# A change to a kernel

A Trainium2 kernel in raw Bass. Each change is traced through the code before it is run; then its result is given, and at the end why.

## The inputs

From the reference program:

~~~python
D_MODEL = 1024
BATCH = 1
SEQ = 256
DEPTH = 1
NSA_WIDTH = D_MODEL // 2
POOL_WIDTH = D_MODEL // 4
SGU_WIDTH = D_MODEL // 4
MIX_WIDTH = NSA_WIDTH + POOL_WIDTH + SGU_WIDTH
NSA_HEADS = 8
NSA_KV_GROUPS = 2
HEADS_PER_GROUP = NSA_HEADS // NSA_KV_GROUPS
HEAD_DIM = NSA_WIDTH // NSA_HEADS
KV_WIDTH = NSA_KV_GROUPS * HEAD_DIM
GATE_WIDTH = NSA_HEADS * 3
CMP_STRIDE = 16
CMP_LEN = 2 * CMP_STRIDE
CMP_HIDDEN = 2 * HEAD_DIM
SEL_BLOCK = 64
SEL_TOPK = 16
N_LOCAL_SEL = 2
SEL_RATIO = SEL_BLOCK // CMP_STRIDE
SEL_AGG = (1.0, 2.0, 2.0, 2.0, 1.0)
FORCE_SCORE = 1e9
WINDOW = 512
Q_BLOCK = 128
REL_BUCKETS = 32
REL_MAX_DIST = 1024
POOL_WINDOWS = (2, 4, 8, 16)
POOL_GROUPS = len(POOL_WINDOWS)
POOL_CH = POOL_WIDTH // POOL_GROUPS
SGU_GROUPS = 4
SGU_CH = SGU_WIDTH // SGU_GROUPS
SGU_CHUNK = 128
IN_WIDTHS = (NSA_WIDTH, KV_WIDTH, KV_WIDTH, KV_WIDTH, KV_WIDTH, KV_WIDTH, KV_WIDTH,
             GATE_WIDTH, POOL_WIDTH, SGU_WIDTH, SGU_WIDTH)
MEM_LEN = 256
def setup_inputs(seed=0):
    out = dict(first_inputs(seed))
    for name, value in second_inputs(seed + 1).items():
        if name != "x":
            out[name + "_2"] = value
    return out
def setup_inputs(seed=0):
    import zlib
    import numpy as np
    out = dict(_drawn_inputs(seed))
    spreads = {}
    factors = {'cmp_b1': 8.0,
     'cmp_b2': 8.0,
     'sgu_norm_b': 8.0,
     'conv_b': 6.864,
     'mlstm_head_norm_w_2': 7.432}
    for name, (base, spread) in spreads.items():
        noise = np.random.default_rng([zlib.crc32(name.encode()), seed]).standard_normal(out[name].shape)
        drawn = base * np.exp(spread * noise) if base else spread * noise
        out[name] = __import__('jax').numpy.asarray(drawn.astype(out[name].dtype))
    for name, factor in factors.items():
        out[name] = (out[name] * factor).astype(out[name].dtype)
    return out
~~~

## The kernel

This version passes the check below. Parts that the changes do not touch are left out, as marked.

~~~python
from contextlib import ExitStack
import concourse.bass as bass
from concourse import mybir
F32 = mybir.dt.float32
F32R = mybir.dt.float32r
ALU = mybir.AluOpType
ACT = mybir.ActivationFunctionType
AX = mybir.AxisListType
P = 128
S = 256
META = 16
T = META + S
D = 1024
KT = D // P
HEADS, GROUPS, HD = 8, 2, 64
# ... lines 16 to 19 left out
E_TILES = 16
# ... lines 21 to 28 left out
SLOTS = 4
# ... lines 30 to 34 left out
CHUNK = {}
NCHUNKS = 0
for _name, _n in _LAYOUT:
    CHUNK[_name] = NCHUNKS
    NCHUNKS += _n
_TILES = dict(sgu_v=1, cmp=1, vsw=1, sgu_mix=1, pool_mix=2, mv=2, mv2=2, down=8, conv_out=8, lout=2, oz=8)
TILE = {}
_t = 0
for _name, _n in _LAYOUT:
    TILE[_name] = _t
# ... lines 45 to 56 left out
NORM_X, NORM_MEM, NORM_MIX, NORM_X1, NORM_MEMOUT, NORM_X2, NORM_FFN, NORM_H0, NORM_H1, NORM_FINAL = range(10)
# ... lines 58 to 61 left out
ACT_CONV = ACT_FFN + FFN_TILES
ACT_LSTM = ACT_CONV + E_TILES
SQ_H1, SQ_FINAL = 32, 40
EARLY = 3
# ... lines 66 to 75 left out
class Chain:
    def __init__(self, eng, sem):
        self.eng, self.sem, self.count = eng, sem, 0
        self.earlier = 0
    def begin_round(self, i, notes):
        self.earlier, self.body_end = notes * i, self.count + notes
    def end_rounds(self, rounds, notes):
        assert self.count == self.body_end
        self.earlier, self.count = 0, self.count + notes * (rounds - 1)
    def note(self, ins):
        ins.then_inc(self.sem, 1)
        self.count += 1
        return ins
    def wait(self):
        self.eng.wait_ge(self.sem, self.count + self.earlier)
# ... lines 91 to 93 left out
def build(nc, weights, x_in, mem_in, meta_in, params, final_gain, rel_bias, onehot, out, bias_rows):
    with ExitStack() as ctx:
# ... lines 96 to 102 left out
        w_hi = sb("w_hi", [P, SLOTS, D], F32R)
        w_lo = sb("w_lo", [P, SLOTS, D], F32R)
# ... lines 105 to 124 left out
        small = sb("small", [P, 160])
        AR = sb("AR", [P, 12200])
        def col(name, i=0, w=1):
            return cst[:, COL[name] + i:COL[name] + i + w]
        def ar(off, *dims):
            n = 1
            for d in dims:
                n *= d
            v = AR[:, off:off + n]
            if len(dims) == 1:
                return v
            if len(dims) == 2:
                return v.rearrange("p (a b) -> p a b", a=dims[0])
            if len(dims) == 3:
                return v.rearrange("p (a b c) -> p a b c", a=dims[0], b=dims[1])
            return v.rearrange("p (a b c d) -> p a b c d", a=dims[0], b=dims[1], c=dims[2])
# ... lines 141 to 161 left out
        KTm = ar(8448, KT, S)
# ... lines 163 to 166 left out
        mv = ar(11532, 2, 2)
        rs2 = ar(11536, 2)
# ... lines 169 to 175 stand in the diff
        final_row = ar(3584, D)
        scaled = ar(0, 2, 512)
# ... lines 178 to 181 left out
        vg = sqv[:, 512:1024].rearrange("p (a b) -> p a b", a=2)
# ... lines 183 to 210 left out
        def v_meta(h, rows=slice(0, META_ROWS)):
# ... lines 212 to 240 left out
        SC = psum("scores", 1024)
# ... lines 242 to 257 left out
        hi_ready, lo_ready, chunk_done = sem("hi_ready"), sem("lo_ready"), sem("chunk_done")
# ... lines 259 to 270 left out
        act_ready, act_hi, act_lo = sem("act_ready"), sem("act_hi"), sem("act_lo")
# ... lines 272 to 277 left out
        pool_padded, pool_diff, pool_mixed = sem("pool_padded"), sem("pool_diff"), sem("pool_mixed")
        sgu_gated, mix_hi, mix_lo, kc_zero = sem("sgu_gated"), sem("mix_hi"), sem("mix_lo"), sem("kc_zero")
# ... lines 280 to 282 left out
        scores, max_ready, exped, probs, turned, copied, outs = (
            sem("scores"), sem("max_ready"), sem("exped"), sem("probs"), sem("turned"), sem("copied"), sem("outs"))
# ... lines 285 to 297 left out
        row_loaded, half_done, half_squared, half_based, final_root, final_rstd, final_ready = (
            sem("row_loaded"), sem("half_done"), sem("half_squared"), sem("half_based"), sem("final_root"), sem("final_rstd"),
            [sem("final_ready0"), sem("final_ready1")])
        vec_steps, act_steps, pool_steps = sem("vec_steps"), sem("act_steps"), sem("pool_steps")
        def acc(t):
# ... lines 303 to 308 stand in the diff
            return wide_acc("up", r, S)
        def conv_acc(r):
            return wide_acc("conv_in", r, T)
        def wait_evacuated(eng, t, i=0):
            eng.wait_ge(evacuated[t % 2], t // 2 + 1 + 2 * i)
        def wait_chunk(eng, n, i=0):
            eng.wait_ge(chunk_done, n + 1 + 4 * i)
        def freed(ins, t):
            ins.then_inc(evacuated[t % 2], 1)
        def wait_y(eng, update):
            eng.wait_ge(y_ready, 7 * update + 7)
            wait_evacuated(eng, TILE[("w_out", "mo", "down")[update]] + KT - 1)
# ... lines 321 to 323 left out
        def a_hi(k, w=S):
            return AH[:, tile_cols(k, w)]
        def a_lo(k, w=S):
            return AL[:, tile_cols(k, w)]
        def wait_rstd(eng, e):
            eng.wait_ge(rstd_ready, (NORM_X, NORM_X1, NORM_X2, NORM_H0, NORM_H1).index(e) + 1)
# ... lines 330 to 347 left out
        def _(sp):
            def load(n, i=0):
                if n >= SLOTS:
                    sp.wait_ge(lo_ready, n - SLOTS + 1 + 4 * i)
# ... lines 352 to 368 left out
            first = SLOTS + 2
# ... lines 370 to 380 left out
        def _(pool):
            chain = Chain(pool, pool_steps)
            def sum_squares(ready, lo):
                ready(0)
                for m in range(1, KT - 1):
                    ready(m)
                    ins = nc.gpsimd.tensor_tensor(SS[:, lo:T], SQ[:, 0, lo:T] if m == 1 else SS[:, lo:T], SQ[:, m, lo:T], ALU.add)
# ... lines 388 to 456 left out
        def _(act):
# ... lines 458 to 463 left out
            def ahead(n, i=0):
                if n + AHEAD < NCHUNKS:
                    hi(n + AHEAD, i)
# ... lines 467 to 537 left out
            def swap(j, name):
                wait_evacuated(act, TILE[name])
                for a, b in ((0, HD), (HD, 0)):
                    nc.scalar.activation(kS[a:a + HD, j, :], kT[b:b + HD, j, :], ACT.Copy).then_inc(swapped, 1)
# ... lines 542 to 550 left out
            nc.scalar.activation(rstd_m[:, 0:S], spread_mem(), ACT.Copy).then_inc(mem_rstd, 1)
            act.wait_ge(cmp_hidden, 1)
            nc.scalar.activation(hk, OB[1][:, 0:32], ACT.Gelu_apprx_tanh, bias=col("cmp_b1", 0)).then_inc(cmp_copied, 1)
            act.wait_ge(hc_zero, 1)
            for r in range(4):
                nc.scalar.activation(hc[:, :, r, 0:NCMP], OB[0][:, 0:32].rearrange("p (g c) -> p g c", g=2)[:, :, 0:NCMP],
                                     ACT.Gelu_apprx_tanh, bias=col("cmp_b1", 1)).then_inc(cmp_copied, 1)
# ... lines 558 to 563 left out
            nc.scalar.activation(gT[0:24, :], gT[0:24, :], ACT.Exp, scale=-1.0).then_inc(gate_exp, 1)
            def out_hi(j):
                act.wait_ge(outs, j + 1)
                nc.scalar.activation(a_hi(j), OB[j % 2][:, 0:S], ACT.Copy).then_inc(act_hi, 1)
            def fill_act(h):
                if h == 0:
# ... lines 570 to 575 left out
                    freed(last, t)
                    act.wait_ge(cp_turned, 1)
                    nc.scalar.activation(PcT[:, :, :], OB[0][:, 0:512].rearrange("p (g t) -> p g t", g=2),
                                         ACT.Copy).then_inc(cp_copied, 1)
                if h == GELU_HEAD:
                    wait_evacuated(act, TILE["sgu_v"])
                    chain.wait()
                    nc.scalar.activation(vg[:, :, :], vg[:, :, :], ACT.Gelu_apprx_tanh).then_inc(sgu_gelu, 1)
# ... lines 584 to 589 stand in the diff
                    ahead(n)
                act.wait_ge(max_ready, h + 1)
# ... lines 592 to 597 left out
                chain.wait()
# ... lines 599 to 606 left out
                if h < HEADS - 1:
                    ahead(n + 1)
                if h >= 2 and h % 2 == 0:
                    out_hi(h // 2 - 1)
# ... lines 611 to 627 stand in the diff
                ahead(n)
                to_y(t, m, "g_mix_post", n, out_acc(m))
            def v_act(name, q):
# ... lines 631 to 633 left out
                freed(nc.scalar.activation(VM[:, 2 * h:2 * h + 2, :, :].rearrange("p r b c -> p b r c"),
                                           acc(t)[:, :].rearrange("p (b r c) -> p b r c", b=2, r=2), ACT.Copy), t)
# ... lines 636 to 659 left out
            def m_copy(h):
# ... lines 661 to 663 left out
                nc.scalar.activation(PTm[:, h % 2, :, :], PTB[:, (h % 2) * 512:(h % 2) * 512 + 512].rearrange("p (m t) -> p m t", m=2),
                                     ACT.Copy).then_inc(m_copied, 1)
            def m_hi(h):
                act.wait_ge(m_outs, h + 1)
                nc.scalar.activation(AH[:, EDGE + 2 * h * S:EDGE + (2 * h + 2) * S], OB[h % 2][:, :], ACT.Copy).then_inc(act_hi, 1)
# ... lines 669 to 696 left out
            ahead(CHUNK["up"] + 1)
            take_root(NORM_X2, S, loaded=True)
            ahead(CHUNK["up"] + 2)
            keep_rstd(NORM_X2, S)
            nc.scalar.activation(small[:, 157:158], eps_col, ACT.Gelu_apprx_tanh)
            taps = col("ffn_conv", 0, 176).rearrange("p (a b) -> p a b", b=8)
# ... lines 703 to 709 stand in the diff
                                         scale=taps[:, span(p + 2 * i, 1), 4 * v + 2]).then_inc(f_init, 1)
                    if hidden is not None:
                        (ffn_gelu, ffn_hidden)[v](p - 1, i, hidden)
# ... lines 713 to 715 left out
            def ffn_hidden(p, i, dst):
                act.wait_ge(act_ready, p + 1 + 2 * i)
                nc.scalar.activation(dst, Ft[:, p % 2, :], ACT.Copy).then_inc(act_hi, 1)
# ... lines 719 to 734 left out
            ahead(CHUNK["conv_in"])
            act.wait_ge(meta_loaded, 16)
            to_hi_and_square(0, 2, "g_conv")
# ... lines 738 to 756 stand in the diff
                ahead(n)
                ahead(n + 1)
                wait_evacuated(act, t)
                nc.scalar.activation(XH[:, m, EDGE:EDGE + T], XR[:, m, :], ACT.Copy, scale=col("g_mlstm", m)).then_inc(raw_hi, 1)
# ... lines 761 to 768 left out
            for m in range(KT):
                ahead(CHUNK["lq"] + m)
                if m == 0:
                    wait_evacuated(act, TILE["lgates"])
                    nc.scalar.activation(gx[0:36, :], gx[0:36, :], ACT.Identity, bias=col("gate_b")[0:36]).then_inc(g_raw, 1)
# ... lines 774 to 777 left out
            def decay(h):
# ... lines 779 to 784 left out
                rows = SC[:, 640:640 + S]
                nc.scalar.activation(Dl[0:META_ROWS, L_META], rows[0:META_ROWS, :], ACT.Exp,
                                     bias=acol[0:META_ROWS, 2, h:h + 1]).then_inc(l_decay, 1)
                nc.scalar.activation(Dl[:, L_FIRST], rows, ACT.Exp, bias=acol[:, 0, h:h + 1]).then_inc(l_decay, 1)
                nc.scalar.activation(Dl[:, L_SECOND], rows[:, P:S], ACT.Exp, bias=acol[:, 1, h:h + 1]).then_inc(l_decay, 1)
            def probs_hi(h):
# ... lines 791 to 793 left out
                nc.scalar.activation(PH[0:META_ROWS, L_META], PF[0:META_ROWS, L_META], ACT.Copy).then_inc(l_phi, 1)
                nc.scalar.activation(PH[:, S:L_PARTS], PF[:, S:L_PARTS], ACT.Copy).then_inc(l_phi, 1)
# ... lines 796 to 826 left out
            def l_hi(h):
                for v in range(4):
                    act.wait_ge(l_turned, 2 * h + v // 2 + 1)
                    nc.scalar.activation(l_out(AH, 4 * h + v), SC[:, v * S:(v + 1) * S], ACT.Copy,
                                         scale=col("head_norm", 4 * h + v)).then_inc(act_hi, 1)
            for h in range(LHEADS):
# ... lines 833 to 840 left out
                for half, q in ((1, 1), (1, 0), (0, 1), (0, 0)):
                    if half == 0:
                        act.wait_ge(l_den, h + 1)
                    nc.scalar.activation(so[:, q, half * S:(half + 1) * S], num_acc(q, half)[:, 0:S], ACT.Square,
                                         accum_out=ssq[:, 2 * half + q:2 * half + q + 1]).then_inc(l_squared, 1)
# ... lines 846 to 848 left out
                nc.scalar.activation(lroot, msq, ACT.Sqrt, bias=eps_col, scale=1.0 / 512).then_inc(l_root, 1)
# ... lines 850 to 863 left out
            def square_half(i):
                if i % 2 == 0:
                    act.wait_ge(half_done, i // 2 + 1)
                else:
                    wait_chunk(act, CHUNK["lout"] + 8 * (i // 2) + 7)
# ... lines 869 to 878 left out
            for b in range(2):
                chain.link(square_half(2 + b))
# ... lines 881 to 887 stand in the diff
        def _(pe):
            def sum_strips(src, w, start, stop, bank=OB[1]):
                w //= STRIPS
                for r in range(STRIPS):
                    last = nc.tensor.matmul(bank[r * STRIP:(r + 1) * STRIP, 0:w], ones_d[:, 0:STRIP], src[:, r * w:(r + 1) * w],
# ... lines 893 to 902 left out
            def stat_x(e, count, w):
                for k in range(KT):
                    if k % 2 == 0:
                        pe.wait_ge(sq_ready, KT * count + k + 2)
                    last = sum_strips(SQ[:, k, T - w:T], w, k == 0, k == KT - 1)
                last.then_inc(stat_ready, 1)
            def stat_sum(e, count, last_ready, w):
                pe.wait_ge(sum_ready, count)
# ... lines 911 to 913 left out
            def stat_y(e, count):
# ... lines 915 to 919 left out
                pe.wait_ge(sum_ready, count)
                add_tokens(SS, True, False)
                pe.wait_ge(last_sq, count)
# ... lines 923 to 932 left out
            def begin(n, t, first, i=0, depth=2):
                pe.wait_ge(lo_ready, n + 1 + 4 * i)
                if first and t >= depth:
                    pe.wait_ge(evacuated[t % 2], t // 2 - depth // 2 + 1 + 2 * i)
            def three(o, n, j, h, l, start, stop):
                s = n % SLOTS
                wh, wl = w_hi[:, s, j * P:(j + 1) * P], w_lo[:, s, j * P:(j + 1) * P]
                nc.tensor.matmul(o, wh, h, start=start, stop=False)
                nc.tensor.matmul(o, wh, l, start=False, stop=False)
                return nc.tensor.matmul(o, wl, h, start=False, stop=stop)
            def side_by_side(count, n, t, o, xh, xl, u):
                for c in range(count):
                    begin(n + c, t + c, True, depth=2 if c < 2 else 4)
                for first in range(0, KT, 2):
# ... lines 947 to 953 left out
                    for k in (first, first + 1):
                        cols = slice(k * P, (k + 1) * P)
                        pe.wait_ge(raw_lo, 8 * u + k + 1)
                        for c in range(count):
                            last = nc.tensor.matmul(o(c), w_hi[:, (n + c) % SLOTS, cols], xl(k), start=False, stop=(k == KT - 1))
                            if k == KT - 1:
                                last.then_inc(chunk_done, 1)
            def chunk(n, t, xh, xl, w, i=0, k0=0, nk=KT, total=KT, ready=None, order=None, between=None, o=None, depth=2):
                begin(n, t, k0 == 0, i, depth)
                o = acc(t)[:, 0:w] if o is None else o
                order = order or range(k0, k0 + nk)
                for k in order:
                    j = k - k0
                    if between and j == KT // 2:
                        between()
                    if ready:
# ... lines 970 to 979 stand in the diff
                    if second and b == 1:
                        second()
                    for k in range(KT):
                        if between and b == 0 and k == KT // 2:
# ... lines 984 to 991 stand in the diff
                return XH[:, k, EDGE:EDGE + T - META]
            def xl(k):
                return XL[:, k, EDGE:EDGE + T - META]
# ... lines 995 to 1007 left out
            def spread_x():
                pe.wait_ge(inverted, NORM_X + 1)
                for r in range(STRIPS):
                    nc.tensor.matmul(OB[0][r % 2 * 64:r % 2 * 64 + 64, S + r // 2:S + r // 2 + 1], root[:, 0:S // STRIPS],
# ... lines 1012 to 1019 stand in the diff
            chunk(CHUNK["kw"], TILE["kw"], xh, xl, S, depth=4)
            chunk(*query(0), xh, xl, S, depth=4)
            pe.wait_ge(mem_sq, 1)
            for k in range(KT):
                last = sum_strips(KTm[:, k, :], S, k == 0, k == KT - 1, PTB)
            last.then_inc(stat_ready, 1)
            pe.wait_ge(cmp_in, 1)
            for c in range(2):
# ... lines 1028 to 1030 left out
                for k in range(KT):
                    j, cols = KT * c + k, slice(k * P, (k + 1) * P)
                    rows = slice(2048 + 64 * j, 2048 + 64 * (j + 1))
# ... lines 1034 to 1036 left out
                last.then_inc(chunk_done, 2)
# ... lines 1038 to 1090 left out
            def qk(h):
# ... lines 1092 to 1100 left out
                for b in range(2):
                    for c in range(2):
                        rows = slice(c * HD, (c + 1) * HD)
# ... lines 1104 to 1119 left out
            def pv(h):
# ... lines 1121 to 1125 left out
                if r == 0 and j >= 2:
                    pe.wait_ge(act_lo, j - 1)
# ... lines 1128 to 1141 left out
            for h in range(HEADS):
# ... lines 1143 to 1145 left out
                elif h < HEADS - 1:
# ... lines 1147 to 1158 left out
                    chunk(CHUNK[name] + c, TILE[name] + c, *x, S)
                    pv(h - 1)
                    chunk(CHUNK[name] + c + 1, TILE[name] + c + 1, *x, S)
# ... lines 1162 to 1171 stand in the diff
            pool_products()
            pv(HEADS - 1)
# ... lines 1174 to 1191 stand in the diff
            def raw_ready(u):
                return lambda k: pe.wait_ge(raw_lo, 8 * u + k + 1)
# ... lines 1194 to 1213 left out
            def m_pv(h):
# ... lines 1215 to 1217 left out
                if h >= 2:
                    pe.wait_ge(act_lo, ACT_MEM + h - 1)
# ... lines 1220 to 1361 left out
            def rows_product(n, o, x, j, b, last, first=False):
                w = n % SLOTS
                hi, lo = (p(j)[:, b * P:(b + 1) * P] for p in x)
                c = slice((j % 2) * 512, (j % 2 + 1) * 512)
                nc.tensor.matmul(o, hi, w_hi[:, w, c], start=first, stop=False)
                nc.tensor.matmul(o, hi, w_lo[:, w, c], start=False, stop=False)
                return nc.tensor.matmul(o, lo, w_hi[:, w, c], start=False, stop=last)
            def rows_chunk(n, c, o, t=None):
                pe.wait_ge(lo_ready, n + 1)
# ... lines 1371 to 1376 left out
                last.then_inc(chunk_done, 1)
            for h in range(LHEADS):
                n, t = CHUNK["oz"] + 8 * h, TILE["oz"] + 2 * h
                o = [acc(t)[:, :], acc(t + 1)[:, :]]
                for c in range(4):
# ... lines 1382 to 1384 left out
                    if h == 0 and c == 1:
                        pe.wait_ge(l_vcopied, E_TILES)
# ... lines 1387 to 1396 left out
            t = TILE["lout"]
            for half in range(2):
                o = [acc(t + b)[:, :] if half == 0 else SC[:, span(b, 512)] for b in range(2)]
                for b in range(2):
                    if half == 0:
                        pe.wait_ge(evacuated[(t + b) % 2], (t + b) // 2)
# ... lines 1403 to 1420 stand in the diff
            chain = Chain(dve, vec_steps)
            V = nc.vector
            def lo(n, i=0):
                dve.wait_ge(hi_ready, n + 1 + 4 * i)
                s = n % SLOTS
                V.tensor_tensor(w_lo[:, s, :], raw[:, s, :], w_hi[:, s, :].bitcast(F32), ALU.subtract).then_inc(lo_ready, 1)
            def ahead(n, i=0):
                if n + AHEAD < NCHUNKS:
                    lo(n + AHEAD, i)
# ... lines 1430 to 1434 left out
            def apply_norm(pre, gain, a, r, h, l, k):
# ... lines 1436 to 1439 left out
                if k >= 0 and (pre == PRE_X or k % 2 == 0):
                    dve.wait_ge(normed_hi, 8 * pre + k + 1)
                    V.tensor_tensor(l(k), SQ[:, k, a:T], h(k).bitcast(F32), ALU.subtract).then_inc(normed_lo, 1)
            def raw_rest(u, gain, a, k):
                dve.wait_ge(raw_hi, 8 * u + k + 1)
                V.scalar_tensor_tensor(out=XL[:, k, EDGE:EDGE + T - a], in0=XR[:, k, a:T], scalar=col(gain, k),
                                       in1=XH[:, k, EDGE:EDGE + T - a].bitcast(F32), op0=ALU.mult, op1=ALU.subtract).then_inc(raw_lo, 1)
            def post_norm(e, update, gain, a, first=None, between=None):
# ... lines 1448 to 1453 left out
                def scale(k, n=2):
# ... lines 1455 to 1491 left out
            for v, name in enumerate(("kc", "vc")):
                n, t = CHUNK[name], TILE[name]
                wait_chunk(dve, n)
                for g in range(GROUPS):
                    rows = slice(g * HD, (g + 1) * HD)
# ... lines 1497 to 1566 left out
            for g in range(GROUPS):
                rows = slice(g * HD, (g + 1) * HD)
# ... lines 1569 to 1623 left out
            def fill_dve(h):
                if h == 1:
# ... lines 1626 to 1628 left out
                    chain.wait()
# ... lines 1630 to 1634 left out
                if h == 2:
# ... lines 1636 to 1639 left out
                    chain.wait()
# ... lines 1641 to 1646 left out
                if h == 4:
                    V.tensor_tensor(vn[:, :, :], vn[:, :, :], col("sgu_b", 0, 256).unsqueeze(1).to_broadcast([P, 2, 256]), ALU.add).then_inc(sgu_normed, 1)
# ... lines 1649 to 1653 left out
                if h == 6:
# ... lines 1655 to 1657 left out
                    V.tensor_tensor(pd, pd, pT[:, :, META:T], ALU.subtract).then_inc(pool_diff, 1)
            def fill_late(h):
                if h == 1:
                    for j in range(2):
                        n, t = CHUNK["sgu_u"] + j, TILE["sgu_u"] + j
                        wait_chunk(dve, n)
                        freed(V.tensor_tensor(uT[:, j, :], acc(t)[:, 0:S], rstd[:, META:T], ALU.mult), t)
                    dve.wait_ge(mem_hi, 1)
                    V.tensor_tensor(ML[:, :, :], mem_raw, MH[:, :, :].bitcast(F32), ALU.subtract).then_inc(mem_lo, 1)
                if h == 2:
                    for j in range(2):
                        n, t = CHUNK["pool"] + j, TILE["pool"] + j
                        wait_chunk(dve, n)
# ... lines 1671 to 1681 stand in the diff
                    freed(V.tensor_tensor(vg[:, :, :].rearrange("p j (n t) -> p j n t", n=2),
                                          acc(t)[:, :].rearrange("p (j n t) -> p j n t", j=2, n=2),
                                          sbias.unsqueeze(2).to_broadcast([P, 2, 2, P]), ALU.add), t)
# ... lines 1685 to 1700 stand in the diff
                dve.wait_ge(scores, h + 1)
                if h:
                    dve.wait_ge(turned, h)
                two = slice(h - h % 2, h - h % 2 + 2)
                sc2 = SC[:, :].rearrange("p (c s) -> p c s", c=2)
# ... lines 1706 to 1709 left out
                chain.wait()
                last.then_inc(max_ready, 1)
# ... lines 1712 to 1727 left out
                chain.wait()
# ... lines 1729 to 1731 left out
                if h < HEADS - 1:
                    ahead(n + 1)
                if h >= 2 and h % 2 == 0:
                    out_lo(h // 2 - 1)
# ... lines 1736 to 1745 stand in the diff
            post_norm(NORM_MIX, 0, "g_mem_pre", META, lambda: ahead(CHUNK["mv"]), lambda: ahead(CHUNK["mv"] + 1))
            ahead(CHUNK["mv"] + 2)
# ... lines 1748 to 1762 left out
            def m_lo(h):
                dve.wait_ge(act_hi, ACT_MEM + h + 1)
                V.tensor_tensor(AL[:, EDGE + 2 * h * S:EDGE + (2 * h + 2) * S], OB[h % 2][:, :], AH[:, EDGE + 2 * h * S:EDGE + (2 * h + 2) * S].bitcast(F32),
                                ALU.subtract).then_inc(act_lo, 1)
# ... lines 1767 to 1788 left out
                ahead(CHUNK["mo"] + m)
            post_norm(NORM_MEMOUT, 1, "g_ffn_pre", META)
# ... lines 1791 to 1796 stand in the diff
                for v in range(2):
                    n, t = CHUNK["up"] + 2 * p + v, TILE["up"] + 2 * p + v
                    wait_chunk(dve, n, i)
# ... lines 1800 to 1812 stand in the diff
                dve.wait_ge(f_init, 2 * p + v + 1 + 4 * i)
                chain.link(V.scalar_tensor_tensor(out=dst[:, 1:S], in0=Ut[:, v, 0:S - 1], scalar=taps[:, span(p + 2 * i, 1), 4 * v + 1],
# ... lines 1815 to 1817 left out
            ffn_dve(0, 0, first=True)
            ffn_dve(1, 0, second=True)
# ... lines 1820 to 1832 left out
            ahead(CHUNK["conv_in"])
            invert_root(NORM_H0, T)
            ahead(CHUNK["conv_in"] + 1)
            wait_rstd(dve, NORM_H0)
            V.tensor_tensor(rstd2, rstd[:, :], rstd[:, :], ALU.mult).then_inc(squared_rstd, 1)
# ... lines 1838 to 1854 stand in the diff
                V.scalar_tensor_tensor(out=Yc, in0=CX[:, 0:T], scalar=ctaps[:, span(i, 1), 0], in1=Yc, op0=ALU.mult, op1=ALU.add).then_inc(c_conv, 1)
                if not first:
# ... lines 1857 to 1863 stand in the diff
                chain.link(V.tensor_tensor(Yc, Yc, ZZ, ALU.mult))
                wait_chunk(dve, n + 3, i)
                freed(V.tensor_tensor(Fc, conv_acc(3), Yc, ALU.mult), t + 3)
                if not first:
                    ahead(n + 3, i)
                dve.wait_ge(act_hi, base_hi + 1 + i)
# ... lines 1870 to 1877 stand in the diff
            for m in range(KT):
# ... lines 1879 to 1881 left out
                freed(V.tensor_tensor(XR[:, m, :], acc(t)[:, 0:T], XR[:, m, :], ALU.add), t)
# ... lines 1883 to 1899 left out
            for m in range(KT):
# ... lines 1901 to 1904 left out
                if m == 1:
# ... lines 1906 to 1909 left out
                    chain.wait()
                    for a in range(0, META_ROWS, STRIP):
                        chain.note(V.memset(absent[a:a + META, :], 0.0))
                if m == 2:
# ... lines 1914 to 1916 left out
                    chain.wait()
# ... lines 1918 to 2054 left out
                        last = V.tensor_tensor(scaled[:, b, :], acc(TILE["lout"] + b)[:, :], final_row[:, 0:512], ALU.mult)
# ... lines 2056 to 2068 left out
def _pack_weights(np, a):
    ar = np.arange
# ... lines 2071 to 2078 left out
    def deep(w):
        rows = [w[r:r + D] for r in range(0, w.shape[0], D)]
# ... lines 2081 to 2085 left out
    q, kc, vc, ks, vs, kw, vw, gt, pin, u, v = np.split(w, np.cumsum([512] + [128] * 6 + [24, 256, 256]), axis=1)
# ... lines 2087 to 2091 left out
    hidden = [_tiles(np, a["cmp_w1"][0, kv].reshape(2048, P)[r:r + D], ar(P)) for r in (0, D) for kv in range(2)]
# ... lines 2093 to 2097 left out
    up = a["w_up"][0]
# ... lines 2099 to 2103 left out
        for part in (1, 2, 3, 0):
# ... lines 2105 to 2115 left out
def _pack_params(np, a):
    def cols(v):
        return v.reshape(-1, P).T
    def rows(v):
# ... lines 2120 to 2182 left out
~~~

## The check

Each version is built for the chip and then run in the instruction-level simulator with its race detector on. The run must end, and the outputs must be finite and agree with the reference within bounds. A version can fail by a data race, a semaphore race, a deadlock, NaN or inf, wrong values, a read of memory that it has not written, or a refusal by the build. The simulator fills memory that was never written with NaN and refuses most reads of bytes that still belong to an earlier tile.

## Change 1, to the kernel above

~~~diff
--- before.py
+++ after.py
@@ -169,7 +169,6 @@
         mx4 = ar(11540, 4)
         sm4 = ar(11544, 4)
         rc4 = ar(11548, 4)
-        t512 = ar(11552, 512)
         ch = ar(4096, S)
         SS = ar(11552, T)
         pick = sb("pick", [P, STRIPS])
@@ -303,6 +302,9 @@
             return ACC[t % 2]
         def wide_acc(name, r, w):
             return acc(TILE[name] + r)[:, 0:w] if r < 2 else SC[:, (r - 2) * 512:(r - 2) * 512 + w]
+        def pool_part(r, j):
+            rows = slice(r * HD, (r + 1) * HD)
+            return rows, acc(TILE["pool_mix"] + r)[rows, j * S:(j + 1) * S]
         def out_acc(m):
             return (SC[:, 0:S], SC[:, 512:512 + S], OB[0][:, 0:S])[m] if m < EARLY else acc(TILE["w_out"] + m)[:, 0:S]
         def up_acc(r):
@@ -584,6 +586,10 @@
                 if h == 2:
                     act.wait_ge(sgu_var, 1)
                     nc.scalar.activation(rs2, mv[:, :, 1], ACT.Sqrt, bias=eps_col).then_inc(sgu_root, 1)
+            def keep_mem_keys(c):
+                n, t = CHUNK["mk"] + c, TILE["mk"] + c
+                wait_chunk(act, n)
+                freed(nc.scalar.activation(KTm[:, c, :], acc(t)[:, 0:S], ACT.Copy), t)
             for h in range(HEADS):
                 n = CHUNK["sgu_v"] + 2 * h
                 if h < HEADS - 1:
@@ -611,17 +617,22 @@
                 if h == 0:
                     act.wait_ge(mem_normed, 1)
                     nc.scalar.activation(MH[:, :, :], mem_raw, ACT.Copy).then_inc(mem_hi, 1)
+                if 3 <= h < HEADS - 1:
+                    keep_mem_keys(2 * (h - 3))
                 act.wait_ge(turned, h + 1)
                 nc.scalar.activation(PTx[:, :, :], PTB[:, :].rearrange("p (b t) -> p b t", b=2)[:, :, 0:384],
                                      ACT.Copy).then_inc(copied, 1)
+                if 3 <= h < HEADS - 1:
+                    keep_mem_keys(2 * (h - 3) + 1)
                 fill_act(h)
+            act.wait_ge(sgu_gated, 1)
             for j in range(2):
-                wait_evacuated(act, TILE["pool_mix"])
-                wait_evacuated(act, TILE["pool_mix"] + 1)
-                nc.scalar.activation(a_hi(4 + j), t512[:, j * S:(j + 1) * S], ACT.Copy).then_inc(mix_hi, 1)
-            for j in range(2):
-                act.wait_ge(sgu_gated, 1)
                 nc.scalar.activation(a_hi(6 + j), vg[:, j, :], ACT.Copy).then_inc(mix_hi, 1)
+            act.wait_ge(pool_mixed, 1)
+            for r in range(2):
+                for j in range(2):
+                    rows, mixed = pool_part(r, j)
+                    nc.scalar.activation(a_hi(4 + j)[rows], mixed, ACT.Copy, scale=col("pool_scale", j)[rows]).then_inc(mix_hi, 1)
             out_hi(3)
             for m in range(KT):
                 n, t = CHUNK["w_out"] + m, TILE["w_out"] + m
@@ -703,7 +714,9 @@
             def ffn_act(p, i, hidden, second=False):
                 for v in range(2):
                     n, t = CHUNK["up"] + 2 * p + v, TILE["up"] + 2 * p + v
-                    if hidden is not None and not (second and v == 0):
+                    if second and v == 0:
+                        ahead(n + 1, i)
+                    if hidden is not None and not second:
                         ahead(n, i)
                     wait_evacuated(act, t, i)
                     nc.scalar.activation((Gt, Vt)[v][:, p % 2, :], Ut[:, v, :], ACT.Identity, bias=taps[:, span(p + 2 * i, 1), 4 * v + 3],
@@ -738,19 +751,24 @@
             ahead(CHUNK["conv_in"] + 1)
             take_root(NORM_H0, T, loaded=True)
             ahead(CHUNK["conv_in"] + 2)
+            ahead(CHUNK["conv_in"] + 3)
             keep_rstd(NORM_H0, T)
             nc.scalar.activation(small[:, 157:158], eps_col, ACT.Sigmoid)
-            def conv_act(i, first=False):
+            ahead(CHUNK["conv_in"] + 4)
+            def conv_act(i, order=range(4)):
                 n, t = CHUNK["conv_in"], TILE["conv_in"]
-                for c in range(0 if first else 3):
-                    ahead(n + c, i)
+                for c in order:
+                    if c < 3:
+                        ahead(n + c, i)
                 wait_evacuated(act, t + 2, i)
                 nc.scalar.activation(SZ, ZZ, ACT.Sigmoid).then_inc(c_sig, 1)
-                ahead(n + 3, i)
+                if 3 in order:
+                    ahead(n + 3, i)
                 wait_evacuated(act, t + 3, i)
                 nc.scalar.activation(a_hi(i, T), Fc, ACT.Copy).then_inc(act_hi, 1)
-            conv_act(0, first=True)
-            with act.Fori(1, E_TILES) as i:
+            conv_act(0, ())
+            conv_act(1, (1, 2, 3))
+            with act.Fori(2, E_TILES) as i:
                 conv_act(i)
             for m in range(KT):
                 n, t = CHUNK["conv_out"] + 2 * m, TILE["conv_out"] + m
@@ -881,7 +899,6 @@
                 act.wait_ge(half_based, 1)
                 nc.scalar.activation(small[:, 46 + b:47 + b], small[:, 42 + b:43 + b], ACT.Sqrt, bias=small[:, 44 + b:45 + b],
                                      scale=1.0 / D).then_inc(final_root, 1)
-            for b in range(2):
                 act.wait_ge(final_rstd, b + 1)
                 nc.scalar.activation(final[:, b, 0:512], scaled[:, b, :], ACT.Copy, scale=small[:, 48 + b:49 + b]).then_inc(final_ready[b], 1)
         @block.tensor
@@ -970,10 +987,27 @@
                         ready(k)
                     last = three(o, n, j, xh(k), xl(k), k0 == 0 and k == order[0], k0 + nk == total and k == order[-1])
                 last.then_inc(chunk_done, 1)
+            def high_first(n, t):
+                s, o = n % SLOTS, acc(t)[:, 0:S]
+                pe.wait_ge(hi_ready, n + 1)
+                for k in range(KT):
+                    nc.tensor.matmul(o, w_hi[:, s, k * P:(k + 1) * P], xh(k), start=(k == 0), stop=False)
+                    nc.tensor.matmul(o, w_hi[:, s, k * P:(k + 1) * P], xl(k), start=False, stop=False)
+                pe.wait_ge(lo_ready, n + 1)
+                for k in range(KT):
+                    last = nc.tensor.matmul(o, w_lo[:, s, k * P:(k + 1) * P], xh(k), start=False, stop=(k == KT - 1))
+                last.then_inc(chunk_done, 1)
             def slots(part, n, cols):
                 a, b = sorted((n % SLOTS, (n + 1) % SLOTS))
                 return part[:, a:b + 1:b - a, cols]
-            def pair_tokens(n, t, xh, xl, between=None, second=None, bank=None, depth=2):
+            def pair_tokens(n, t, xh, xl, between=None, second=None, bank=None, depth=2, high=False):
+                if high:
+                    pe.wait_ge(hi_ready, n + 2)
+                    o = bank[:, 0:S].rearrange("p (r c) -> p r c", r=2)
+                    for x in (xh, xl):
+                        for k in range(KT):
+                            nc.tensor.matmul(o, x(k)[:, 0:P], slots(w_hi, n, slice(k * P, (k + 1) * P)), start=(k == 0 and x is xh),
+                                             stop=False)
                 begin(n + 1, t, True, depth=depth)
                 for b in range(2):
                     o = (acc(t) if bank is None else bank)[:, b * S:(b + 1) * S].rearrange("p (r c) -> p r c", r=2)
@@ -984,8 +1018,9 @@
                             between()
                         cols = slice(k * P, (k + 1) * P)
                         wh, wl = slots(w_hi, n, cols), slots(w_lo, n, cols)
-                        nc.tensor.matmul(o, xh(k)[:, b * P:(b + 1) * P], wh, start=(k == 0), stop=False)
-                        nc.tensor.matmul(o, xl(k)[:, b * P:(b + 1) * P], wh, start=False, stop=False)
+                        if not (high and b == 0):
+                            nc.tensor.matmul(o, xh(k)[:, b * P:(b + 1) * P], wh, start=(k == 0), stop=False)
+                            nc.tensor.matmul(o, xl(k)[:, b * P:(b + 1) * P], wh, start=False, stop=False)
                         last = nc.tensor.matmul(o, xh(k)[:, b * P:(b + 1) * P], wl, start=False, stop=(k == KT - 1))
                 last.then_inc(chunk_done, 2)
             def xh(k):
@@ -1012,8 +1047,8 @@
                                             pick[:, r:r + 1], start=True, stop=True)
                 spread_rstd(NORM_X, S)
             chunk(CHUNK["kc"], TILE["kc"], xh, xl, S, ready=x_ready)
-            chunk(CHUNK["vc"], TILE["vc"], xh, xl, S)
-            pair_tokens(CHUNK["vsw"], TILE["vsw"], xh, xl, lambda: stat_x(NORM_X, 0, S), spread_x, SC[:, 0:512], depth=4)
+            high_first(CHUNK["vc"], TILE["vc"])
+            pair_tokens(CHUNK["vsw"], TILE["vsw"], xh, xl, lambda: stat_x(NORM_X, 0, S), spread_x, SC[:, 0:512], depth=4, high=True)
             chunk(CHUNK["ks"], TILE["ks"], xh, xl, S, o=SC[:, 512:512 + S], depth=4)
             pe.wait_ge(rel_loaded, 32)
             nc.tensor.matmul(PTB[0:HEADS, 512:1024], rb[:, :], hot[0:33, :], start=True, stop=True).then_inc(bias_vec, 1)
@@ -1162,10 +1197,11 @@
                 else:
                     sgu_products()
                     pv(h - 1)
-                    pe.wait_ge(max_ready, HEADS)
                     pe.wait_ge(act_lo, 3)
-                    for m in range(EARLY):
+                    for m in (2, 0, 1):
                         pe.wait_ge(lo_ready, CHUNK["w_out"] + m + 1)
+                        if m == 0:
+                            pe.wait_ge(max_ready, HEADS)
                         for k in range(3):
                             three(out_acc(m), CHUNK["w_out"] + m, k, a_hi(k), a_lo(k), k == 0, False)
                 turn(h)
@@ -1174,18 +1210,19 @@
             def mix_ready(k):
                 if k < 4:
                     pe.wait_ge(act_lo, k + 1)
+                elif k < 6:
+                    for r in range(2):
+                        wait_evacuated(pe, TILE["pool_mix"] + r)
                 else:
-                    pe.wait_ge(mix_lo, k - 3)
-            for m in range(KT):
-                n = CHUNK["w_out"] + m
-                if m >= EARLY:
-                    chunk(n, TILE["w_out"] + m, a_hi, a_lo, S)
-                    continue
-                for k in (4, 5, 6, 7, 3):
-                    if m == 0:
-                        mix_ready(k)
-                    last = three(out_acc(m), n, k, a_hi(k), a_lo(k), False, k == 3)
-                last.then_inc(chunk_done, 1)
+                    pe.wait_ge(mix_lo, k - 5)
+            for k in (6, 7, 4, 5, 3):
+                mix_ready(k)
+                for m in range(EARLY):
+                    last = three(out_acc(m), CHUNK["w_out"] + m, k, a_hi(k), a_lo(k), False, k == 3)
+                    if k == 3:
+                        last.then_inc(chunk_done, 1)
+            for m in range(EARLY, KT):
+                chunk(CHUNK["w_out"] + m, TILE["w_out"] + m, a_hi, a_lo, S)
             stat_y(NORM_MIX, 1)
             for q in range(2):
                 pair_tokens(CHUNK["mv"] + 2 * q, TILE["mv"] + q, mem_h, mem_l, (lambda: spread_tokens(NORM_MIX)) if q == 0 else None)
@@ -1403,18 +1440,21 @@
                     for f in range(4):
                         nc.tensor.matmul(o[b][:, f * P:(f + 1) * P], XR[:, 4 * half + f, META + b * P:META + (b + 1) * P], ident[:, :],
                                          is_transpose=True, start=(f == 0), stop=False)
-                for c in range(8):
-                    n = CHUNK["lout"] + 8 * half + c
-                    pe.wait_ge(lo_ready, n + 1)
-                    if half == 0:
-                        pe.wait_ge(act_lo, ACT_LSTM + 2 * c + 2)
+                for group in ([c] for c in range(8)) if half == 0 else ([0], [1], [2], [3], [4, 5, 6, 7]):
                     for b in range(2):
-                        for j in (2 * c, 2 * c + 1):
-                            last = rows_product(n, o[b], x, j, b, j == 15)
-                        if b == 0 and c == 7:
-                            last.then_inc(half_done, 1)
-                    last.then_inc(chunk_done, 1)
-                    if half == 0 and c == 1:
+                        for c in group:
+                            n = CHUNK["lout"] + 8 * half + c
+                            if b == 0:
+                                pe.wait_ge(lo_ready, n + 1)
+                            if b == 0 and half == 0:
+                                pe.wait_ge(act_lo, ACT_LSTM + 2 * c + 2)
+                            for j in (2 * c, 2 * c + 1):
+                                last = rows_product(n, o[b], x, j, b, j == 15)
+                            if b:
+                                last.then_inc(chunk_done, 1)
+                            elif c == 7:
+                                last.then_inc(half_done, 1)
+                    if half == 0 and group == [1]:
                         l_turn(LHEADS - 1)
         @block.vector
         def _(dve):
@@ -1671,11 +1711,6 @@
                         if j == 0:
                             dve.wait_ge(mem_lo, 1)
                         freed(V.tensor_tensor(pT[:, j, META:T], acc(t)[:, 0:S], rstd[:, META:T], ALU.mult), t)
-                if 3 <= h < HEADS - 1:
-                    for c in range(2 * (h - 3), 2 * (h - 3) + 2):
-                        n, t = CHUNK["mk"] + c, TILE["mk"] + c
-                        wait_chunk(dve, n)
-                        freed(V.tensor_copy(KTm[:, c, :], acc(t)[:, 0:S]), t)
                 if h == HEADS - 1:
                     t = TILE["sgu_mix"]
                     dve.wait_ge(sgu_mixed, 1)
@@ -1685,16 +1720,6 @@
                     wait_evacuated(dve, t)
                     dve.wait_ge(sgu_gelu, 2)
                     V.tensor_tensor(vg[:, :, :], vg[:, :, :], uT[:, :, :], ALU.mult).then_inc(sgu_gated, 1)
-                    dve.wait_ge(pool_mixed, 1)
-                    for r in range(2):
-                        t, rows = TILE["pool_mix"] + r, slice(r * HD, (r + 1) * HD)
-                        for j in range(2):
-                            last = V.tensor_scalar(t512[rows, j * S:(j + 1) * S], acc(t)[rows, j * S:(j + 1) * S],
-                                                   col("pool_scale", j)[rows], None, ALU.mult)
-                            if j == 0:
-                                chain.note(last)
-                        chain.wait()
-                        freed(last, t)
             dve.wait_ge(bias_loaded, 64)
             for h in range(HEADS):
                 n = CHUNK["sgu_v"] + 2 * h
@@ -1736,10 +1761,14 @@
                 fill_late(h)
             for j in range(2):
                 dve.wait_ge(mix_hi, 1 + j)
-                V.tensor_tensor(a_lo(4 + j), t512[:, j * S:(j + 1) * S], a_hi(4 + j).bitcast(F32), ALU.subtract).then_inc(mix_lo, 1)
-            for j in range(2):
-                dve.wait_ge(mix_hi, 3 + j)
                 V.tensor_tensor(a_lo(6 + j), vg[:, j, :], a_hi(6 + j).bitcast(F32), ALU.subtract).then_inc(mix_lo, 1)
+            for r in range(2):
+                dve.wait_ge(mix_hi, 4 + 2 * r)
+                for j in range(2):
+                    rows, mixed = pool_part(r, j)
+                    last = V.scalar_tensor_tensor(out=a_lo(4 + j)[rows], in0=mixed, scalar=col("pool_scale", j)[rows],
+                                                  in1=a_hi(4 + j)[rows].bitcast(F32), op0=ALU.mult, op1=ALU.subtract)
+                freed(last, TILE["pool_mix"] + r)
             out_lo(3)
             for m in range(KT):
                 ahead(CHUNK["w_out"] + m)
@@ -1791,6 +1820,7 @@
             ahead(CHUNK["up"])
             invert_root(NORM_X2, S)
             ahead(CHUNK["up"] + 1)
+            ahead(CHUNK["up"] + 2)
             wait_rstd(dve, NORM_X2)
             taps = col("ffn_conv", 0, 176).rearrange("p (a b) -> p a b", b=8)
             def ffn_dve(p, i, first=False, second=False):
@@ -1800,13 +1830,13 @@
                     if not first:
                         dve.wait_ge(u_tapped, 2 * p + v - 1 + 4 * i)
                     freed(V.tensor_tensor(Ut[:, v, :], up_acc((2 * p + v) % 4), rstd[:, META:T], ALU.mult), t)
-                    if first and v == 0:
-                        ahead(n + 2, i)
+                    if second and v == 0:
+                        ahead(n + 1, i)
                     if v:
                         ffn_taps(p, 0, i)
                     elif not first:
                         ffn_taps(p - 1, 1, i)
-                    if not first and not (second and v == 0):
+                    if not first and not second:
                         ahead(n, i)
             def ffn_taps(p, v, i):
                 dst = (Gt, Vt)[v][:, p % 2, :]
@@ -1838,17 +1868,18 @@
             ctaps = col("conv_taps", 0, 48).rearrange("p (a b) -> p a b", b=3)
             chain.link(V.memset(CX[:, 0:2], 0.0))
             base_hi = ACT_CONV
-            def conv_dve(i, first=False):
+            def conv_dve(i, first=False, second=False):
                 n, t = CHUNK["conv_in"], TILE["conv_in"]
                 wait_chunk(dve, n, i)
                 freed(V.tensor_tensor(cT, conv_acc(0), rstd2, ALU.mult), t)
-                if not first:
+                if not first and not second:
                     ahead(n, i)
                 wait_chunk(dve, n + 1, i)
                 wait_evacuated(dve, t, i)
                 freed(V.tensor_tensor(CX[:, 2:T + 2], conv_acc(1), cT, ALU.mult), t + 1)
                 if first:
                     ahead(n + 2, i)
+                    ahead(n + 3, i)
                 wait_evacuated(dve, t + 1, i)
                 chain.link(V.tensor_scalar(Yc, CX[:, 2:T + 2], ctaps[:, span(i, 1), 2], None, ALU.mult))
                 chain.link(V.scalar_tensor_tensor(out=Yc, in0=CX[:, 1:T + 1], scalar=ctaps[:, span(i, 1), 1], in1=Yc, op0=ALU.mult, op1=ALU.add))
@@ -1857,7 +1888,7 @@
                     ahead(n + 1, i)
                 wait_chunk(dve, n + 2, i)
                 freed(V.tensor_tensor(ZZ, conv_acc(2), rstd[:, :], ALU.mult), t + 2)
-                ahead(n + (3 if first else 2), i)
+                ahead(n + (4 if first else 2), i)
                 dve.wait_ge(c_sig, 1 + i)
                 chain.link(V.tensor_tensor(ZZ, ZZ, SZ, ALU.mult))
                 dve.wait_ge(c_scaled, 1 + i)
@@ -1870,8 +1901,9 @@
                 V.tensor_tensor(a_lo(i, T), Fc, a_hi(i, T).bitcast(F32), ALU.subtract).then_inc(act_lo, 1)
             dve.wait_ge(squared_rstd, 1)
             conv_dve(0, first=True)
-            chain.count -= 4
-            with dve.Fori(1, E_TILES) as i:
+            conv_dve(1, second=True)
+            chain.count -= 8
+            with dve.Fori(2, E_TILES) as i:
                 chain.begin_round(i, 4)
                 conv_dve(i)
             chain.end_rounds(E_TILES, 4)
~~~

### Trace

1. Diff in order, no judgement.
- `t512` (AR 11552) goes; `SS` keeps its columns. `pool_part` names half-partition views of `ACC[t % 2]`.
- ACT: `keep_mem_keys` takes over the `KTm` copies and the `freed` of the mk tiles; the sgu hi parts come first; the pool hi parts are read straight from PSUM; `mix_hi` ends at 6.
- ACT `ffn_act`, the conv lead-in, `conv_act` and `Fori(2, …)`: weight-split calls move. The final root and copy loops merge.
- PE: `high_first`; `pair_tokens(high=True)` into `SC[:, 0:512]`; early w_out order (2, 0, 1); new `mix_ready`; k-outer tail; lout groups.
- DVE: mk copies and t512 scaling go; pool lo parts come from PSUM; split calls move; two conv rounds peeled, `chain.count -= 8`.

2. `high_first` omits `begin`. Could it write an occupied bank? `begin` waits on `evacuated` only when `t >= depth`. The tile layout is left out; kc and vc are the first two products PE issues, into two ACC banks, and kw follows with `depth=4`, which fits vc being tile 1. `hi_ready >= n+1` covers `w_hi`; kc's `ready=x_ready` ran over all eight k; `lo_ready` precedes the `w_lo` products. `start` is true once, at k=0, and `stop` at the last low product.

3. `pair_tokens(high=True)`: chunks n and n+1 need `hi_ready >= n+2`, and that is the wait. Start is set only for `k == 0 and x is xh`, on SC columns 0–255. For b=0 only `wl` products follow, all accumulating. At b=1, k=0, `start` clears the bits of the whole bank. Does this lose b=0? The Trainium skill's PSUM page says bits are cleared, not data, and b=0 has had its last addition, so its sums survive. `stat_x`, called at k=4, writes `OB[1]`, another bank.

4. mk copies. At h=3 ACT waits for chunk mk+0, then `turned >= 4`; PE issues chunk c, `pv(h-1)`, chunk c+1, then `turn(h)`. Can ACT block PE? `pv(2)` needs the previous head's copy, made at h=2. Chunk c+1 needs the tile two before it, freed at the previous head. At h=4 that is mk+1, freed after PTx of h=3. At h=6, chunks 6 and 7 end the run. No cycle appears. `evacuated` gets increments from both ACT and DVE, but for the mk tiles PE cannot start tile t+2 before tile t is freed, so these increments on each parity are causally serial. The removed DVE waits were `wait_chunk(mk+c)`; `lo` still waits for `hi_ready`. The body of `hi` is left out, as are the later readers of `KTm`.

5. Pool mix. ACT increments `mix_hi`: sgu 1, 2; r=0 gives 3, 4; r=1 gives 5, 6. DVE waits for 1, 2, then 4, then 6. Do ACT and DVE read one bank together? DVE touches tile r only after both ACT reads of that tile; ACT is then on the other bank. `pool_mixed >= 1` formerly covered both tiles for DVE and now does so for ACT. The operands are legal: one PSUM tensor, one SBUF tensor and a [64,1] scalar starting on the same partition as that tensor.

6. Only j=1 carries `freed`. Does it cover j=0's `a_lo(4)`? The PSUM page makes VectorE's queue strict FIFO. That concerns issue order. The removed block's r=1, j=0 write also reached its ACT reader through the j=1 increment alone, its `chain.wait()` being emitted after both operations; so the check has accepted this same engine order. PE then waits on both pool tiles, and that implies `mix_hi` 6 as well. `mix_lo` is awaited at k−5 = 1, 2: matching two increments.

7. Early w_out: m=2 writes `OB[0]` before `max_ready`. `act_lo >= 3` means out 2's ACT and DVE reads of `OB[0]` are over; heads 6 and 7 use `OB[1]`. m=0 still waits for `max_ready >= 8` before SC. Waiting for `lo_ready` of w_out+2 first only subsumes the others. In the tail, k runs 6, 7, 4, 5, 3 over three separate banks, and `chunk_done` rises in order m=0, 1, 2.

8. ffn splits. DVE: up, up+1, up+2 ahead of the rounds, then up+3 at p=1, v=0; v=1 is skipped by `not second`. ACT likewise: `second and v == 0` gives up+3 and the later call is suppressed. ACT already issued up+2 before `keep_rstd`, so DVE's earlier wait for it adds no cycle.

9. Conv splits. DVE: n, n+1, then in round 0 n+2, n+3, n+4; round 1 skips n and does n+1..n+3; round 2 does four. ACT: n..n+4, nothing in round 0, then 1, 2, 3. Each appears once, in order. Chain: count c0+8−8=c0; at i=2 `earlier` is 8, so the first link waits for c0+9, the true value. At i=15 it starts from c0+60; `end_rounds` leaves c0+64.

10. Deadlock in that lead-in? `AHEAD` is left out. If it is 4, ACT's n+3 before `keep_rstd` needs conv_in chunk 3 finished without rstd. `side_by_side` gives c ≥ 2 `depth=4`, and conv accumulators 2 and 3 lie in SC, which supports four raw products, though the call is left out. If it is 4, ACT's n+4 waits for round 1's first product; that needs at most tile t+2 freed, which DVE does before waiting on `hi` for n+4 or on `c_sig`. No cycle appears in the printed lines.

11. lout, half 1: groups 0–3 singly, then 4–7. Four chunks fit four slots, and their refills depend on chunks 0–3, already counted. `chunk_done` follows b=1 in order; `half_done` fires at b=0, c=7. ACT's merged final loop awaits `final_rstd >= b+1` before the root for b=1. DVE's root waits are left out; per-b counting in ACT fits a per-b producer.

12. Nothing printed fails. The riskiest new access is the shared PSUM read of pool tiles, closed by `dve.wait_ge(mix_hi, 4 + 2 * r)`. The residual risk is a cycle in the left-out conv or final lines. A pass is forecast.

Verdict before the run: it passes the check (chance of passing: 80 in 100).

### Result

The version passed the check. It also gave the right result on a Trainium2 chip.

## Why change 1 passed

A near version failed with a data race:

~~~text
PsumBankConflict: PSUM bank conflict (core 0): DVE READ(acc1) and the earlier Activation READ(acc1) both use PSUM bank 1, partitions 0-31, and nothing orders them: the earlier instruction is Activation instruction #133 and engine DVE is only synchronized with Activation instructions through #131.
Prior Instruction I-612 : ACT Activation out=[dt.float32r@AH_set+1296:[[4640, 64], [1, 256]]] in=[dt.float32@acc1_set+256:[[512, 64], [1, 256]], 0, dt.float32@cst_set+81:[[2470, 64], [1, 1]], 0] func=ActivationFunctionType.Copy  update:S[mix_hi]++1
[cut]
~~~

From that version to this one:

~~~diff
--- before.py
+++ after.py
@@ -303,7 +303,7 @@
         def wide_acc(name, r, w):
             return acc(TILE[name] + r)[:, 0:w] if r < 2 else SC[:, (r - 2) * 512:(r - 2) * 512 + w]
-        def pool_parts(j):
-            rows = [slice(r * HD, (r + 1) * HD) for r in range(2)]
-            return [(part, acc(TILE["pool_mix"] + r)[part, j * S:(j + 1) * S]) for r, part in enumerate(rows)]
+        def pool_part(r, j):
+            rows = slice(r * HD, (r + 1) * HD)
+            return rows, acc(TILE["pool_mix"] + r)[rows, j * S:(j + 1) * S]
         def out_acc(m):
             return (SC[:, 0:S], SC[:, 512:512 + S], OB[0][:, 0:S])[m] if m < EARLY else acc(TILE["w_out"] + m)[:, 0:S]
@@ -630,6 +630,7 @@
                 nc.scalar.activation(a_hi(6 + j), vg[:, j, :], ACT.Copy).then_inc(mix_hi, 1)
             act.wait_ge(pool_mixed, 1)
-            for j in range(2):
-                for rows, mixed in pool_parts(j):
+            for r in range(2):
+                for j in range(2):
+                    rows, mixed = pool_part(r, j)
                     nc.scalar.activation(a_hi(4 + j)[rows], mixed, ACT.Copy, scale=col("pool_scale", j)[rows]).then_inc(mix_hi, 1)
             out_hi(3)
@@ -1210,6 +1211,9 @@
                 if k < 4:
                     pe.wait_ge(act_lo, k + 1)
+                elif k < 6:
+                    for r in range(2):
+                        wait_evacuated(pe, TILE["pool_mix"] + r)
                 else:
-                    pe.wait_ge(mix_lo, {6: 1, 7: 2, 4: 4, 5: 6}[k])
+                    pe.wait_ge(mix_lo, k - 5)
             for k in (6, 7, 4, 5, 3):
                 mix_ready(k)
@@ -1759,12 +1763,11 @@
                 dve.wait_ge(mix_hi, 1 + j)
                 V.tensor_tensor(a_lo(6 + j), vg[:, j, :], a_hi(6 + j).bitcast(F32), ALU.subtract).then_inc(mix_lo, 1)
-            for j in range(2):
-                for r, (rows, mixed) in enumerate(pool_parts(j)):
-                    dve.wait_ge(mix_hi, 3 + 2 * j + r)
-                    V.scalar_tensor_tensor(out=a_lo(4 + j)[rows], in0=mixed, scalar=col("pool_scale", j)[rows],
-                                           in1=a_hi(4 + j)[rows].bitcast(F32), op0=ALU.mult, op1=ALU.subtract).then_inc(mix_lo, 1)
             for r in range(2):
-                dve.wait_ge(mix_lo, 5 + r)
-                freed(V.memset(small[:, 91 + r:92 + r], 0.0), TILE["pool_mix"] + r)
+                dve.wait_ge(mix_hi, 4 + 2 * r)
+                for j in range(2):
+                    rows, mixed = pool_part(r, j)
+                    last = V.scalar_tensor_tensor(out=a_lo(4 + j)[rows], in0=mixed, scalar=col("pool_scale", j)[rows],
+                                                  in1=a_hi(4 + j)[rows].bitcast(F32), op0=ALU.mult, op1=ALU.subtract)
+                freed(last, TILE["pool_mix"] + r)
             out_lo(3)
             for m in range(KT):
~~~

The riskiest place is the pool mix, where Activation and DVE now both read the `pool_mix` tiles in PSUM. Tile r occupies one ACC bank and holds both j halves. The Trainium skill's PSUM page states the deciding rule: two engines may not access one bank and 32-partition quadrant at once, reads against reads included.

Here Activation runs `for r in range(2):` outermost. After the two SGU increments, tile 0 raises `mix_hi` to 3 and 4, and tile 1 to 5 and 6. DVE's `dve.wait_ge(mix_hi, 4 + 2 * r)` waits for 4, then 6, so both Activation reads of a tile precede any DVE read of it.

The near version put j outermost: values 3 to 6 stood for (j0,r0), (j0,r1), (j1,r0), (j1,r1). DVE waited for `3 + 2 * j + r`, so at 3 it read tile 0 with Activation's (j1,r0) read still to come. The message fits: the Activation read is `acc1_set+256`, the j=1 half, on 64 partitions, instruction #133, while DVE was synchronized through #131. The DVE half is not printed; it is likely (j0,r0).

The last DVE read then carries `freed(last, TILE["pool_mix"] + r)`, which PE's `mix_ready` awaits for k = 4 and 5.

The trace in hindsight. Step 5 decided it: `mix_hi` counts 3, 4 for tile 0 and 5, 6 for tile 1 agree with waits for 4 and 6, and the near version's message confirms the hazard tested there. Recounted: mk chunks 6 and 7 at h=6, each conv split once, and the chain count from c0+60 to c0+64 all hold. Step 2 rested on the left-out tile layout, step 10 on the left-out `AHEAD`, and step 11 on DVE's left-out root waits. The pass settles those doubts for this version: no hang, no overwritten bank. Step 6's reliance on the j=1 increment alone was also accepted, and the result on the chip was right.

To carry over. When two engines come to read the same PSUM tiles in turn, list every read of each bank by the first engine and check that the second engine's wait value covers the last of them, not just the half it is about to use.
